# A change to a kernel

A Trainium2 kernel in raw Bass. Each change is traced through the code before it is run; then its result is given, and at the end why.

## The inputs

From the reference program:

~~~python
D_MODEL = 1024
BATCH = 1
SEQ = 512
DEPTH = 1
HG_HEADS = 4
HG_KDIM = 128
HG_VDIM = 128
HG_WIDTH = HG_HEADS * HG_KDIM
HG_CHUNK = 64
ATT_GROUPS = ((128, 1), (512, 4), (2048, 16))
ATT_HEADS_PER_GROUP = 4
ATT_HEAD_DIM = 128
N_ATT_HEADS = ATT_HEADS_PER_GROUP * len(ATT_GROUPS)
ATT_QKV_WIDTH = N_ATT_HEADS * ATT_HEAD_DIM
ATT_WIDTH = ATT_HEADS_PER_GROUP * ATT_HEAD_DIM
ATT_BLOCK = 128
ALIBI_MAX = 8.0
COL_WIDTHS = (HG_WIDTH, HG_WIDTH, HG_HEADS * HG_VDIM, HG_HEADS * HG_VDIM,
              ATT_QKV_WIDTH, ATT_QKV_WIDTH, ATT_QKV_WIDTH, D_MODEL, D_MODEL)
IN_COLS = sum(COL_WIDTHS)
D_FF = 2816
CONV_W = 3
N_MOD = 6
EPS = 1e-6
kernel_name = "hybrid_hgrn2_dilated_attn_convffn_adaln"
_drawn_inputs = setup_inputs
def setup_inputs(seed: int = 0) -> dict:
    key = jax.random.key(seed)
    ks = jax.random.split(key, 18)
    nrm = jax.random.normal
    f32 = jnp.float32
    D = D_MODEL
    return {
        "x": nrm(ks[0], (BATCH, SEQ, D), f32),
        "c": nrm(ks[1], (BATCH, D), f32),
        "w_ada": nrm(ks[2], (DEPTH, D, N_MOD * D), f32) * (0.5 * D ** -0.5),
        "b_ada": nrm(ks[3], (DEPTH, N_MOD * D), f32) * 0.01,
        "g_norm_mix": 1.0 + 0.02 * nrm(ks[4], (DEPTH, D), f32),
        "w_in": nrm(ks[5], (DEPTH, D, IN_COLS), f32) * D ** -0.5,
        "lb_logits": 0.1 * nrm(ks[6], (DEPTH + 1, HG_WIDTH), f32),
        "g_hg_norm": 1.0 + 0.02 * nrm(ks[7], (DEPTH, HG_HEADS, HG_VDIM), f32),
        "w_branch_a": nrm(ks[8], (DEPTH, HG_HEADS * HG_VDIM, D), f32) * (HG_HEADS * HG_VDIM) ** -0.5,
        "w_branch_b": nrm(ks[9], (DEPTH, ATT_WIDTH, D), f32) * ATT_WIDTH ** -0.5,
        "w_out": nrm(ks[10], (DEPTH, D, D), f32) * D ** -0.5,
        "g_norm_ffn": 1.0 + 0.02 * nrm(ks[11], (DEPTH, D), f32),
        "w_up": nrm(ks[12], (DEPTH, D, 2 * D_FF), f32) * D ** -0.5,
        "conv_w": nrm(ks[13], (DEPTH, CONV_W, D_FF), f32) * CONV_W ** -0.5,
        "conv_b": 0.01 * nrm(ks[14], (DEPTH, D_FF), f32),
        "w_down": nrm(ks[15], (DEPTH, D_FF, D), f32) * D_FF ** -0.5,
        "g_final": 1.0 + 0.02 * nrm(ks[16], (D,), f32),
    }
def setup_inputs(seed=0):
    import zlib
    import numpy as np
    out = dict(_drawn_inputs(seed))
    spreads = {}
    factors = {'b_ada': 3.143,
     'g_norm_mix': 4.412,
     'lb_logits': 8.0,
     'g_hg_norm': 7.074,
     'g_norm_ffn': 13.767,
     'conv_b': 39.059,
     'g_final': 8.287}
    for name, (base, spread) in spreads.items():
        noise = np.random.default_rng([zlib.crc32(name.encode()), seed]).standard_normal(out[name].shape)
        drawn = base * np.exp(spread * noise) if base else spread * noise
        out[name] = __import__('jax').numpy.asarray(drawn.astype(out[name].dtype))
    for name, factor in factors.items():
        out[name] = (out[name] * factor).astype(out[name].dtype)
    return out
~~~

## The kernel

This version passes the check below. Parts that the changes do not touch are left out, as marked.

~~~python
from contextlib import ExitStack
import numpy as np
import concourse.bass as bass
from concourse import mybir
F32 = mybir.dt.float32
F32R = mybir.dt.float32r
I8 = mybir.dt.int8
ALU = mybir.AluOpType
ACT = mybir.ActivationFunctionType
AX_X = mybir.AxisListType.X
P = 128
D = 1024
S = 512
KT = D // P
TT = S // P
# ... lines 16 to 24 left out
FT = D_FF // P
# ... lines 26 to 30 left out
U_HQ, U_HF, U_HI = 0, 2, 4
U_PAIR = 6
# ... lines 33 to 38 left out
U_UP = U_OUT + 4
# ... lines 40 to 48 left out
SLOT_STAT = U_PAIR + 3 * PAIRS + 2
SLOT_BC = SLOT_STAT + 3
SLOT_ROW = U_A
MOD_FIRST = 8
OUT_HALVES = ((1, 0), (2, 1), (1, 1), (2, 0), (3, 0), (3, 1))
MOD_SLOT, MOD_TWICE = 17, (19, 20, 22, 23, 26)
MOD_UNITS = {}
# ... lines 56 to 61 stand in the diff
def score_banks(p):
    return 2 if p // 2 == 0 else 1
def plan_banks():
    uses, table, turn = [0] * 8, {}, {"gemm": 0, "small": 0, "rows": 0, "start": 0, "mod1": 0, "fourth": 0, "turn": 0, "out": 0}
    def use(name, pool):
        banks = {"gemm": (0, 1, 2), "small": (3, 4, 5, 6, 7), "rows": (2,), "start": (3, 4),
                 "mod1": (5,), "fourth": (7,),
                      "turn": (4, 5, 6, 7), "out": (4, 5, 6, 7, 0, 1, 2, 3)}[pool]
        b = banks[turn[pool] % len(banks)]
        turn[pool] += 1
        table[name] = (b, uses[b])
        uses[b] += 1
    use("cT", "mod1")
# ... lines 75 to 82 stand in the diff
        if u >= 2:
            for t in range(tiles_of(u)):
                use(("g", u, t), "gemm")
        if u >= U_OUT and (u - U_OUT) % 2 == 0:
            for t in range(TT):
                use(("out", (u - U_OUT) // 2, t), "out")
        for name in small_products(u):
            use(name, "small")
    for half in range(2):
        for j in range(KT // 2):
            use(("xT2", half, j), "turn")
# ... lines 94 to 100 left out
def tiles_of(u):
    if U_PAIR <= u < U_HG:
        p, what = divmod(u - U_PAIR, 3)
# ... lines 104 to 140 left out
BANKS = plan_banks()
# ... lines 142 to 149 left out
def layer_kernel(nc, x, c, w_ada, b_ada, g_norm_mix, w_in, lb_logits, g_hg_norm, w_branch_a, w_branch_b, w_out,
                 g_norm_ffn, w_up, conv_w, conv_b, w_down, g_final, out):
    with ExitStack() as ctx:
# ... lines 153 to 156 left out
        whi = [at(f"w_hi{i}", 136 + 8 * i, [P, 2048], F32R) for i in range(2)]
        wlo = [at(f"w_lo{i}", 152 + 8 * i, [P, 2048], F32R) for i in range(2)]
# ... lines 159 to 161 left out
        h_hi = at("h_hi", 168, [P, KT, S], F32R)
        h_lo = at("h_lo", 184, [P, KT, S], F32R)
        x_in = at("x_in", 0, [P, TT, D])
        xn_in = at("xn_in", 16, [P, TT, D])
        ada = [at(f"ada{j}", 32 + 16 * j, [P, KT, 512]) for j in range(KT // 2)]
        part = at("part", 96, [P, 2, 512])
# ... lines 168 to 217 left out
        B_ADA, G_MIX, G_FFN, G_HG, LB, N_VEC = 0, 48, 56, 64, 68, 76
        off = 200.0
        def small(name, cols, rows=P, dt=F32):
# ... lines 221 to 225 left out
        ones = small("ones", P)
# ... lines 227 to 233 left out
        vec = small("vec", N_VEC)
        convc = small("convc", 88)
        mod = small("mod", 48)
# ... lines 237 to 241 left out
        a1 = small("a1", 8)
# ... lines 243 to 247 left out
        rstd = small("rstd", 12)
# ... lines 249 to 255 left out
        assert BASE + off * KB <= nc.sbuf_usable_end, off
        bank = [ctx.enter_context(nc.psum_tensor(f"bank{i}", [P, 512], F32)) for i in range(8)]
        def sem(name):
            return ctx.enter_context(nc.semaphore(name))
        full = [sem(f"bank_full{b}") for b in range(8)]
# ... lines 261 to 267 stand in the diff
        out_used = sem("out_weights_used")
# ... lines 269 to 275 stand in the diff
        part_done = sem("part_done")
        mod1_done = sem("mod1_done")
        mod2_done = sem("mod2_done")
        part_chain = [sem("part_chain0"), sem("part_chain1")]
        gf_in = sem("gf_in")
        masks_done = sem("masks_done")
        consts = sem("consts")
        dchain = sem("dve_chain")
        glast_done = sem("glast_done")
        pchain = sem("pool_chain")
        csig_done, lbd_done = sem("csig_done"), sem("lbd_done")
# ... lines 287 to 293 stand in the diff
        mean0_done = sem("mean0_done")
        h_hi_done = sem("h_hi_done")
        h_lo_done = [sem(f"h_lo{k}") for k in range(KT)]
        ssp_done = sem("ssp_done")
# ... lines 298 to 316 left out
        def claim(eng, name):
            b, n = BANKS[name]
            if n:
                eng.wait_ge(free[b], n)
            return bank[b]
        def filled(ins, name):
            ins.then_inc(full[BANKS[name][0]], 1)
        def ready(eng, name):
            b, n = BANKS[name]
            eng.wait_ge(full[b], n + 1)
            return bank[b]
        def release(ins, name):
            ins.then_inc(free[BANKS[name][0]], 1)
# ... lines 330 to 335 stand in the diff
        def h2_part(half, k):
            return h_tmp2[k // 2 % 2][:, k % 2, HALF[half]]
        def h2_low_engine(half, k):
            return k % 2
        def h2_low_count(half, k):
# ... lines 341 to 348 stand in the diff
            if u < U_HG:
                p, what = divmod(u - U_PAIR, 3)
                return cols_of(w_in, (C_AQ, C_AK, C_AV)[what] + 256 * p)
            if u < U_GA:
                return cols_of(w_in, C_HG + 256 * (u - U_HG))
            if u < U_A:
                return cols_of(w_in, C_GATES + 256 * (u - U_GA))
            if u < U_OUT:
                w, j = (w_branch_a, u - U_A) if u < U_B else (w_branch_b, u - U_B)
                return w[0][:, 512 * j:512 * j + 512].rearrange("(k p) c -> p k c", p=P)
            c, kh = divmod(u - U_OUT, 2)
            return w_out[0][512 * kh:512 * kh + 512, 512 * c:512 * c + 512].rearrange("(k p) c -> p k c", p=P)
# ... lines 361 to 364 left out
        def _(sp):
            def load_unit(u, src, slot):
                sp.wait_ge(hi_done, u - 1)
                sp.wait_ge(lo_done, u - 1)
                width = src.shape[2]
                sp.dma_start(raw[slot][:, :].rearrange("p (k c) -> p k c", c=width), src).then_inc(raw_in[slot], 16)
# ... lines 371 to 399 stand in the diff
                    load_unit(u, unit_source(u), u % 2)
                if u == U_B + 2:
                    ready(sp, ("g", U_B - 1, 3))
                    sp.wait_ge(yblo_done, HEADS)
                    sp.dma_start(x1[:, :, :], x_tok).then_inc(x_again, 16)
                    sp.dma_start(gf_row[:, :], g_final.rearrange("(a d) -> a d", a=1).broadcast_to([P, D])).then_inc(gf_in, 16)
                if u == SLOT_BC + 3:
                    sp.wait_ge(crow_done, 1)
                    sp.dma_start(wg_dram, m_row[:, :, :]).then_inc(wg_out, 16)
                    sp.wait_ge(wg_out, 16)
                    group_rows(0)
                    ready(sp, ("mod2", max(MOD_UNITS)))
                    group_rows(1)
                if SLOT_BC + 3 < u <= SLOT_BC + 5:
                    h = u - SLOT_BC - 2
                    sp.wait_ge(ybfull_done, h - 1)
# ... lines 416 to 418 left out
                for n in MOD_UNITS.get(u - 1, ()):
                    if n >= MOD_FIRST + 2:
                        sp.wait_ge(part_done, n - MOD_FIRST - 1)
                    sp.dma_start(ada2[n % 2][:, :, :], cols_of(w_ada, 256 * n)).then_inc(ada2_in[n % 2], 16)
# ... lines 423 to 431 left out
            sp.wait_ge(y_done, 1)
            sp.dma_start(out_tok[:, 0, :], x1[:, 0, :]).then_inc(out_done, 16)
            for t, half in OUT_HALVES:
                cols = slice(512 * half, 512 * half + 512)
                sp.wait_ge(y_last[t, half], 1)
                sp.dma_start(out_tok[:, t, cols], x1[:, t, cols]).then_inc(out_done, 16)
            sp.wait_ge(out_done, 16 * (1 + len(OUT_HALVES)))
        @block.gpsimd
        def _(pool):
            n_chain = [0]
            def link(ins):
                n_chain[0] += 1
                ins.then_inc(pchain, 1)
                pool.wait_ge(pchain, n_chain[0])
# ... lines 446 to 453 left out
            def inverse_root(first, n):
                cols = slice(first, first + n)
                link(pool.tensor_scalar(rstd[:, cols], ssq[:, cols], 1.0 / D, EPS, ALU.mult, ALU.add))
                pool.tensor_tensor(rstd[:, cols], rstd[:, cols], mhalf[:, 0:n], ALU.pow).then_inc(rstd_done, 1)
# ... lines 458 to 477 left out
            def low_h(k):
                pool.wait_ge(h_hi_done, k + 1)
                pool.tensor_tensor(h_lo[:, k, :], h_part(k), h_hi[:, k, :].bitcast(F32),
                                   ALU.subtract).then_inc(h_lo_done[k], 1)
# ... lines 482 to 489 left out
            def low_part(u, slot):
                pool.wait_ge(hi_done, u + 1)
# ... lines 492 to 495 left out
                ins.then_inc(lo_done, 1)
            for t in range(TT):
                pool.wait_ge(sq_done, t + 1)
                link(pool.tensor_scalar(rstd[:, t:t + 1], ssq[:, t:t + 1], 1.0 / D, EPS, ALU.mult, ALU.add))
                pool.tensor_tensor(rstd[:, t:t + 1], rstd[:, t:t + 1], mhalf[:, 0:1], ALU.pow).then_inc(first_root, 1)
            def low_share(j, u):
                cols = slice(512 * j, 512 * j + 512)
                if j < KT // 2 - 1:
                    pool.wait_ge(hi_share, 2 * j + u + 1)
                else:
                    pool.wait_ge(hi_done, u + 1)
# ... lines 507 to 520 stand in the diff
                low_part(u, u % 2)
                build_masks(levels)
            with pool.Fori(0, U_UP // 2 - 3) as i:
                low_part(2 * i + 6, 0)
                low_part(2 * i + 7, 1)
# ... lines 526 to 542 left out
            def final_weight(t, cols):
                pool.wait_ge(x2_done, 2 * t + (2 if cols.stop == D else 1))
                pool.tensor_tensor(xg[:, t, cols], x1[:, t, cols], gf_row[:, cols], ALU.mult).then_inc(xg_done, 1)
            def last_root(t):
                col = 2 * TT + t
                pool.wait_ge(mean_last, t - (TT - 2) + 1)
                pool.tensor_tensor(rstd[:, col:col + 1], ssq[:, col:col + 1], mhalf[:, 0:1], ALU.pow).then_inc(rstd_done, 1)
# ... lines 550 to 560 left out
        def _(act):
            def high_part(slot, landed):
                act.wait_ge(raw_in[slot], landed - 16)
                act.activation(whi[slot][:, :], raw[slot][:, :], ACT.Copy).then_inc(hi_done, 1)
            def unit_high(u):
# ... lines 566 to 573 left out
                elif u > 2:
                    ready(act, ("g", u - 2, tiles_of(u - 2) - 1))
                    if u == 3:
                        act.wait_ge(hi_done, 3)
                high_part(u % 2, 16 * (u // 2 + 1))
            def rows(dst, r0, src, n):
                act.dma_start(dst[r0:r0 + n, :], src).then_inc(vec_in, 16)
            rows(vec_rows, B_ADA, b_ada.rearrange("l (k p) -> (l k) p", p=P), 48)
            rows(vec_rows, G_MIX, g_norm_mix.rearrange("l (k p) -> (l k) p", p=P), 8)
            rows(vec_rows, G_FFN, g_norm_ffn.rearrange("l (k p) -> (l k) p", p=P), 8)
            rows(vec_rows, G_HG, g_hg_norm.rearrange("l h p -> (l h) p"), 4)
            rows(vec_rows, LB, lb_logits.rearrange("l (k p) -> (l k) p", p=P), 8)
            rows(conv_rows, 0, conv_w.rearrange("l j (k p) -> (l j k) p", p=P), 66)
# ... lines 587 to 604 stand in the diff
            evacuated(act, "cT")
# ... lines 606 to 617 stand in the diff
                if u == SLOT_DIAG:
                    act.wait_ge(f_done, HEADS)
                    act.activation(hp[:, :, :], hp[:, :, :], ACT.Ln).then_inc(logf_done, 1)
                if SLOT_LEVEL <= u < SLOT_LEVEL + LEVELS:
                    level_exp(u - SLOT_LEVEL)
# ... lines 623 to 636 left out
                if u == SLOT_SS + 1:
# ... lines 638 to 640 left out
                    for h in range(HEADS):
                        evacuated(act, ("ss", h))
                        act.activation(o_rs[:, h, :], o_rs[:, h, :], ACT.Exp, scale=-0.5).then_inc(rs_done, 1)
# ... lines 644 to 661 left out
                if SLOT_BC < u <= SLOT_BC + HEADS:
                    h = u - SLOT_BC - 1
                    act.wait_ge(ybfull_done, h + 1)
                    act.activation(yb_hi[:, h, :], og[:, 0, h, :], ACT.Copy).then_inc(ybhi_done, 1)
# ... lines 666 to 680 left out
            def softmax_exp(p):
                g, h0, _ = pair(p)
                for hh in range(2):
                    act.wait_ge(nmax_done, 2 * p + hh + 1)
                    at_ = 0
                    for q in range(TT):
                        n = sum(b[0] == q for b in blocks_of(p)) * P
                        col = (g * TT + q) * HEADS + h0 + hh
                        ins = act.activation(prob[:, hh, at_:at_ + n], prob[:, hh, at_:at_ + n], ACT.Exp, scale=SCALE,
                                             bias=nmax[:, col:col + 1], accum_out=ssum[:, col:col + 1])
# ... lines 691 to 707 left out
            def evacuate(u):
# ... lines 709 to 719 left out
                elif U_PAIR <= u < U_HG:
                    p, what = divmod(u - U_PAIR, 3)
# ... lines 722 to 729 left out
                elif U_HG <= u < U_GA:
# ... lines 731 to 736 left out
                    for t in range(2):
                        h = 2 * (u - U_HG) + t
                        act.wait_ge(yfull_done, h + 1)
                        act.activation(ya_hi[:, h, :], yh[:, h, :], ACT.Copy).then_inc(yahi_done, 1)
# ... lines 741 to 747 left out
                elif U_B <= u < U_OUT:
                    if u == U_B:
                        act.wait_ge(yblo_done, HEADS)
                    for t in range(4):
                        f = 4 * (u - U_B) + t
                        act.wait_ge(mfull_done, f + 1)
                        act.activation(m_hi[:, f, :], sgb[:, f, :], ACT.Copy).then_inc(mhi_done, 1)
# ... lines 755 to 774 left out
            def xn_again(t, cols):
                act.wait_ge(rstd_done, 1 + t)
                act.activation(xn_ffn[:, t, cols], x1[:, t, cols], ACT.Copy,
                               scale=rstd[:, TT + t:TT + t + 1]).then_inc(xn2_done[t], 1)
            def high_pair(half, j):
                k = 2 * j
                act.wait_ge(h2_tmp_done, half * KT // 2 + j + 1)
                act.activation(h_hi[:, k, HALF[half]], h2_part(half, k), ACT.Copy).then_inc(h2_hi_done, 1)
# ... lines 783 to 786 left out
                release(act.activation(h2_part(half, k), b[:, 256:512], ACT.Identity, scale=a2[:, k:k + 1],
                                       bias=mod[:, 24 + k:25 + k]), ("xT2", half, j))
                evacuated(act, ("xT2", half, j))
                act.activation(h_hi[:, k, HALF[half]], h2_part(half, k), ACT.Copy).then_inc(h2_hi_done, 1)
# ... lines 791 to 798 left out
            CW = convc[:, :]
            with act.Fori(0, FT // 2) as i:
                for t in range(2):
                    bk, n = BANKS[f"gate{t}"]
                    act.wait_ge(full[bk], i + (n + 1))
                    act.activation(conv[:, t, :], bank[bk][:, :], ACT.Identity,
                                   scale=CW[:, bass.ds(2 * i + (2 * FT + t), 1)],
                                   bias=CW[:, bass.ds(2 * i + (3 * FT + t), 1)]).then_inc(conv0_done, 1)
# ... lines 807 to 811 left out
                for t in range(2):
                    bk, n = BANKS[f"val{t}"]
                    act.wait_ge(free[bk], i + (n + 1))
                    act.activation(act_hi[:, bass.ds(2 * i + t, 1), :].rearrange("p a s -> p (a s)"), gelu[:, t, :],
                                   ACT.Copy).then_inc(ahi_done, 1)
# ... lines 817 to 819 left out
            def scaled_out(t, cols, landed):
                act.wait_ge(xg_done, t + 1)
                act.activation(x1[:, t, cols], xg[:, t, cols], ACT.Copy,
                               scale=rstd[:, 2 * TT + t:2 * TT + t + 1]).then_inc(landed, 1)
# ... lines 824 to 844 left out
        def _(pe):
            def mm(o, lhsT, rhs, start=True, stop=True, **kw):
                return pe.matmul(o, lhsT, rhs, start=start, stop=stop, **kw)
            def transpose(o, i):
                return pe.transpose(o, i, ident[0:i.shape[0], 0:i.shape[0]])
            pe.wait_ge(consts, 1)
            pe.wait_ge(c_in, 16)
            b = claim(pe, "cT")
            filled(transpose(b[:, 0:KT], c_rows[:, :]), "cT")
            def vector_rows():
                pe.wait_ge(vec_in, 16 * 7)
                b = claim(pe, "vec")
                transpose(b[:, 0:N_VEC], vec_rows[:, :])
                filled(transpose(b[:, N_VEC:N_VEC + 88], conv_rows[:, :]), "vec")
            def modulation(b, col, n, sums):
                pe.wait_ge(part_done, n - MOD_FIRST + 1)
                for t in range(2):
# ... lines 862 to 880 stand in the diff
            def three_passes(o, lhs, rhs, k, last_k, start=None, skip=False):
                for i, (a, bb) in enumerate(((0, 0), (0, 1), (1, 0))):
                    ins = mm(o, lhs[a], rhs[bb], start=(k == 0 and i == 0) if start is None else start and i == 0,
                             stop=k == last_k and i == 2, skip_group_check=skip)
                return ins
            def feature_tile(o, parts, c0, acts, kts=KT):
                for k in range(kts):
                    ins = three_passes(o, [w[:, k, c0:c0 + P] for w in parts], [a[:, k, :] for a in acts], k, kts - 1)
                return ins
            def token_tile(o, parts, acts, tokens, kts=range(KT)):
                for k in kts:
                    ins = three_passes(o, [tokens(a[:, k, :]) for a in acts], [w[:, k, :] for w in parts], k, KT - 1)
# ... lines 893 to 904 left out
            def first_two_tiles(u, width):
                slot = 2 if u == 2 else u % 2
                hi, lo = (w[slot][:, :].rearrange("p (k c) -> p k c", c=width) for w in (whi, wlo))
# ... lines 908 to 910 left out
                pe.wait_ge(hi_done, u + 1)
# ... lines 912 to 925 left out
                pe.wait_ge(lo_done, u + 1)
# ... lines 927 to 930 left out
            def out_products(u):
                c, kh = divmod(u - U_OUT, 2)
                parts = unit_parts(u, u % 2, 512)
# ... lines 934 to 946 left out
            def products(u):
# ... lines 948 to 956 left out
                parts = unit_parts(u, 2 if u == 2 else u % 2, width)
# ... lines 958 to 981 left out
            def small(u):
# ... lines 983 to 1016 left out
                if u == SLOT_O:
# ... lines 1018 to 1021 left out
                    for h in range(HEADS):
                        b = claim(pe, ("o", h))
                        for t in range(TT):
                            tok = slice(t * P, (t + 1) * P)
                            mm(b[:, tok], hv[:, t, h * P:(h + 1) * P], scT[:, h, tok], start=t == 0, stop=False,
                               skip_group_check=True)
# ... lines 1028 to 1037 left out
                for p in range(PAIRS):
# ... lines 1039 to 1053 left out
                    if u == s + 1:
                        for hh in range(2):
                            pe.wait_ge(prob_done, 2 * p + hh + 1)
                            bb = [claim(pe, ("T", p, hh, j)) for j in range(score_banks(p))]
# ... lines 1058 to 1063 left out
                    if u == s + 2:
# ... lines 1065 to 1070 left out
                        for hh in range(2):
# ... lines 1072 to 1075 left out
                            for n, (q, k) in enumerate(blocks):
                                first = n == 0 or blocks[n - 1][0] != q
                                last = n == len(blocks) - 1 or blocks[n + 1][0] != q
# ... lines 1079 to 1081 left out
                if u in (SLOT_STAT, SLOT_STAT + 1):
                    name, src = (("mT", nmax), ("sT", ssum))[u - SLOT_STAT]
# ... lines 1084 to 1089 left out
                if u in (SLOT_ROW, SLOT_ROW + 1):
                    w = u - SLOT_ROW
                    pe.wait_ge(gp_done, 1)
                    for i in range(2):
                        b = claim(pe, ("row", w, i))
                        for k in range(4):
                            n = 8 * w + 4 * i + k
                            ins = transpose(b[:, k * P:(k + 1) * P], gp[:, n:n + 1].broadcast_to([P, P]))
                        filled(ins, ("row", w, i))
                if u - 1 in MOD_UNITS:
                    b = claim(pe, ("mod2", u - 1))
# ... lines 1101 to 1141 stand in the diff
                small(u)
            def two_banks(name):
                return [BANKS[f"{name}{t}"] for t in range(2)]
            def up_step(bks, parts, k, cols, last):
                for t, (bk, _) in enumerate(bks):
                    ins = three_passes(bank[bk][:, cols], [a[:, k, t * P:(t + 1) * P] for a in parts],
                                       [a[:, k, cols] for a in (h_hi, h_lo)], k, KT - 1, skip=True)
                    if k == KT - 1 and last:
                        ins.then_inc(full[bk], 1)
            def up_tiles(name, half, i):
                parts = unit_parts(2 * i + U_UP + half, half, 256)
# ... lines 1153 to 1156 left out
            def first_values():
                hi, lo = (w[1][:, :].rearrange("p (k c) -> p k c", c=256) for w in (whi, wlo))
                pe.wait_ge(hi_done, U_UP + 2)
                for bk, n in two_banks("val"):
                    pe.wait_ge(free[bk], n)
                for k in range(KT):
                    for t, (bk, _) in enumerate(two_banks("val")):
                        for a in (h_hi, h_lo):
                            mm(bank[bk][:, :], hi[:, k, t * P:(t + 1) * P], a[:, k, :], k == 0 and a is h_hi, False,
                               skip_group_check=True)
                pe.wait_ge(lo_done, U_UP + 2)
                for t, (bk, _) in enumerate(two_banks("val")):
                    for k in range(KT):
                        ins = mm(bank[bk][:, :], lo[:, k, t * P:(t + 1) * P], h_hi[:, k, :], False, k == KT - 1,
                                 skip_group_check=True)
                    ins.then_inc(full[bk], 1)
            parts = unit_parts(U_UP, 0, 256)
# ... lines 1174 to 1185 left out
            for i in range(FT // 2):
                u = U_DOWN + i
                parts = unit_parts(u, u % 2, 1024)
# ... lines 1189 to 1203 left out
        def _(dve):
            n_chain = [0]
            def link(ins):
                n_chain[0] += 1
                ins.then_inc(dchain, 1)
                dve.wait_ge(dchain, n_chain[0])
            tt, ts, stt = dve.tensor_tensor, dve.tensor_scalar, dve.scalar_tensor_tensor
# ... lines 1211 to 1215 left out
            def partial_sums(unit, sums):
                for k in range(KT):
                    dst = sums if k % 2 == 0 else unit[:, 1, :]
                    sc = csilu[:, k:k + 1]
                    if k >= 2:
                        dve.wait_ge(part_chain[k % 2], n_part[k % 2])
                        ins = stt(dst, unit[:, k, :], sc, dst, ALU.mult, ALU.add)
                    else:
                        ins = ts(dst, unit[:, k, :], sc, None, ALU.mult)
                    ins.then_inc(part_chain[k % 2], 1)
                    n_part[k % 2] += 1
# ... lines 1227 to 1255 stand in the diff
                tt(h_lo[:, k, :], h_part(k), h_hi[:, k, :].bitcast(F32), ALU.subtract).then_inc(h_lo_done[k], 1)
            def low_h2(half, k):
# ... lines 1258 to 1282 stand in the diff
            link(ts(oml[:, :], lb[:, :], -1.0, 1.0, ALU.mult, ALU.add))
            def make_h2(half, k):
                b = ready(dve, ("xT2", half, k // 2))
                if k >= 4:
                    h2_low_wait(dve, half, k - 4)
                ts(h2_part(half, k), b[:, 0:256], a2[:, k:k + 1], mod[:, 24 + k:25 + k], ALU.mult, ALU.add).then_inc(h2_tmp_done, 1)
            def small_results(u):
                if u == SLOT_DIAG:
                    dve.wait_ge(consts, 2)
                    link(ts(dint[:, :], dint[:, :], 3, None, ALU.bitwise_and))
                    link(ts(dist2[:, :], dint[:, :], FAR, None, ALU.mult))
# ... lines 1294 to 1296 left out
                if u - 2 in MOD_UNITS:
# ... lines 1298 to 1304 left out
                    tt(mod[:, cols], mod[:, cols], vec[:, cols], ALU.add).then_inc(mod2_done, 1)
                if u == max(MOD_UNITS) + 2:
# ... lines 1307 to 1309 left out
                    ts(gp[:, 8:16], mod[:, 40:48], 1.0, None, ALU.add).then_inc(gp_done, 1)
# ... lines 1311 to 1371 left out
            def level_factors(j):
# ... lines 1373 to 1384 left out
                tt(v["p"][:, :, 1, :], v["p"][:, :, 1, :], total, ALU.add).then_inc(p_done, 1)
# ... lines 1386 to 1398 left out
            def softmax_max(p):
# ... lines 1400 to 1402 left out
                for hh in range(2):
# ... lines 1404 to 1430 left out
                    ts(nmax[:, cols], mx[:, 4 * hh:4 * hh + 4], -SCALE, None, ALU.mult).then_inc(nmax_done, 1)
# ... lines 1432 to 1449 left out
            def merge_groups(h):
# ... lines 1451 to 1455 left out
                tt(og[:, 0, h, :], og[:, 0, h, :], og[:, 2, h, :], ALU.add).then_inc(ybfull_done, 1)
                dve.wait_ge(ybhi_done, h + 1)
                tt(yb_lo[:, h, :], og[:, 0, h, :], yb_hi[:, h, :].bitcast(F32), ALU.subtract).then_inc(yblo_done, 1)
            def evacuate(u):
# ... lines 1460 to 1465 left out
                elif u < U_HI:
                    for t in range(2):
# ... lines 1468 to 1470 left out
                        ts(hk[:, h, :], hp[:, h, :], -1.0, 1.0, ALU.mult, ALU.add).then_inc(f_done, 1)
                elif u < U_PAIR:
                    for t in range(TT):
                        b = ready(dve, ("g", u, t))
                        c0 = 256 * (u - U_HI)
                        release(dve.tensor_copy(hv[:, t, c0:c0 + 256], b[:, 0:256]), ("g", u, t))
                elif u < U_HG:
                    p, what = divmod(u - U_PAIR, 3)
# ... lines 1479 to 1516 left out
                elif U_B <= u < U_OUT:
                    for t in range(4):
# ... lines 1519 to 1522 left out
                        tt(sgb[:, f, :], sgb[:, f, :], sga[:, f, :], ALU.add).then_inc(mfull_done, 1)
# ... lines 1524 to 1549 left out
            def mean_square(t):
                dve.wait_ge(ssp_done, TT + t + 1)
                stt(ssq[:, TT + t:TT + t + 1], ssp[:, 4 * t + 1:4 * t + 2], 1.0 / D, mean0[:, t:t + 1], ALU.mult,
                    ALU.add).then_inc(ssq_done, 1)
            def xn_again(t, cols):
                dve.wait_ge(rstd_done, 1 + t)
                ts(xn_ffn[:, t, cols], x1[:, t, cols], rstd[:, TT + t:TT + t + 1], None, ALU.mult).then_inc(xn2_done[t], 1)
# ... lines 1557 to 1594 left out
            CW = convc[:, :]
            with dve.Fori(0, FT // 2) as i:
                for t in range(2):
# ... lines 1598 to 1600 left out
                    stt(tt_, bank[bk][:, 0:S - 1], CW[:, bass.ds(2 * i + (FT + t), 1)], tt_, ALU.mult,
                        ALU.add).then_inc(tap_done, 1)
                    dve.wait_ge(tap_done, 2 * i + t + 1)
                    tt_ = conv[:, t, 2:S]
                    stt(tt_, bank[bk][:, 0:S - 2], CW[:, bass.ds(2 * i + t, 1)], tt_, ALU.mult,
                        ALU.add).then_inc(free[bk], 1)
                for t in range(2):
# ... lines 1608 to 1610 left out
                    tt(gelu[:, t, :], gelu[:, t, :], bank[bk][:, :], ALU.mult).then_inc(free[bk], 1)
                for t in range(2):
                    dve.wait_ge(ahi_done, 2 * i + t + 1)
                    hi = act_hi[:, bass.ds(2 * i + t, 1), :].rearrange("p a s -> p (a s)")
                    lo = act_lo[:, bass.ds(2 * i + t, 1), :].rearrange("p a s -> p (a s)")
                    tt(lo, gelu[:, t, :], hi.bitcast(F32), ALU.subtract).then_inc(alo_done, 1)
# ... lines 1617 to 1626 left out
            def full_mean(t):
                col = 2 * TT + t
                dve.wait_ge(sq_done, TT + 2 * t + 2)
                stt(ssq[:, col:col + 1], ssp[:, 2 * t + 1:2 * t + 2], 1.0 / D, ssq[:, col:col + 1], ALU.mult,
                    ALU.add).then_inc(mean_last, 1)
# ... lines 1632 to 1636 left out
            for t in range(TT):
                for half in range(2):
# ... lines 1639 to 1641 left out
                    tt(x1[:, t, cols], x1[:, t, cols], b[:, :], ALU.add).then_inc(x2_done, 1)
# ... lines 1643 to 1667 left out
~~~

## The check

Each version is built for the chip and then run in the instruction-level simulator with its race detector on. The run must end, and the outputs must be finite and agree with the reference within bounds. A version can fail by a data race, a semaphore race, a deadlock, NaN or inf, wrong values, a read of memory that it has not written, or a refusal by the build. The simulator fills memory that was never written with NaN and refuses most reads of bytes that still belong to an earlier tile.

## Change 1, to the kernel above

~~~diff
--- before.py
+++ after.py
@@ -56,6 +56,7 @@
 for _u in range(MOD_SLOT, MOD_SLOT + 11):
     _n = MOD_FIRST + sum(len(v) for v in MOD_UNITS.values())
     MOD_UNITS[_u] = tuple(range(_n, _n + (2 if _u in MOD_TWICE else 1)))
+MOD_GROUPS = ((0,), (1,), (2, 3), (4, 5), (6, 7))
 def pair(p):
     g = p // 2
     return g, 2 * (p % 2), ORDER[g]
@@ -75,8 +76,8 @@
     use("vec", "rows")
     for k in range(KT):
         use(("xT", 0, k), "start")
-    for j in range(KT // 2):
-        use(("mod1", j), "mod1")
+    for g in range(len(MOD_GROUPS)):
+        use(("mod1", g), "mod1")
     for u, t, pool in ((0, 0, "gemm"), (0, 1, "gemm"), (1, 0, "gemm"), (1, 1, "fourth")):
         use(("g", u, t), pool)
     for u in range(U_UP):
@@ -261,7 +262,7 @@
         free = [sem(f"bank_free{b}") for b in range(8)]
         raw_in = [sem(f"raw_in{i}") for i in range(2)]
         hi_done = sem("hi_done")
-        share_in = [sem(f"share_in{j}") for j in range(KT // 2)]
+        share_in = [[sem(f"share_in{j}_{u}") for u in range(2)] for j in range(KT // 2)]
         hi_share, lo_share = sem("hi_share"), sem("lo_share")
         lo_done = sem("lo_done")
         down_used = sem("down_used")
@@ -269,7 +270,7 @@
         x_in_s = [sem(f"x_landed{t}") for t in range(TT)]
         x_again = sem("x_again")
         c_in, vec_in = sem("c_in"), sem("vec_in")
-        ada_in = [[sem(f"ada_in{j}_{q}") for q in range(4)] for j in range(KT // 2)]
+        ada_in = [[sem(f"ada_in{g}_{q}") for q in range(4)] for g in range(len(MOD_GROUPS))]
         first_root = sem("first_root")
         pair_done = sem("ada_pair_summed")
         ada2_in = [sem(f"ada2_in{i}") for i in range(2)]
@@ -287,7 +288,7 @@
         lb_done = sem("lb_done")
         sq_done = sem("sq_done")
         rstd_done = sem("rstd_done")
-        xn_done = sem("xn_done")
+        xn_done = [sem(f"xn_done{t}") for t in range(TT)]
         xn2_done = [sem(f"xn_ffn_tile{t}") for t in range(TT)]
         h2_tmp_done, h2_hi_done = sem("h2_tmp_done"), sem("h2_hi_done")
         h2_lo_done = [[sem(f"h2_lo_{eng}_half{half}") for eng in ("dve", "pool")] for half in range(2)]
@@ -330,6 +331,9 @@
         def evacuated(eng, name):
             b, n = BANKS[name]
             eng.wait_ge(free[b], n + 1)
+        def group_columns(g):
+            k0, n = MOD_GROUPS[g][0], len(MOD_GROUPS[g]) * P
+            return ada[k0 // 2][:, :, 256 * (k0 % 2):256 * (k0 % 2) + 2 * n]
         def h_part(k):
             return h_tmp[:, k % 4, :]
         HALF = [slice(0, S // 2), slice(S // 2, S)]
@@ -341,8 +345,8 @@
             return sum(h2_low_engine(half, j) == h2_low_engine(half, k) for j in range(k + 1))
         def h2_low_wait(eng, half, k):
             eng.wait_ge(h2_lo_done[half][h2_low_engine(half, k)], h2_low_count(half, k))
-        def cols_of(w, c0):
-            return w[0][:, bass.ds(c0, 256)].rearrange("(k p) c -> p k c", p=P)
+        def cols_of(w, c0, n=256):
+            return w[0][:, bass.ds(c0, n)].rearrange("(k p) c -> p k c", p=P)
         def unit_source(u):
             if u < U_PAIR:
                 return cols_of(w_in, 256 * u)
@@ -371,29 +375,24 @@
             def group_rows(h):
                 sp.dma_start(wg[h % 2][:, :, :], wg_dram[h:h + 1].broadcast_to([P, NG, S])).then_inc(wg_in[h % 2], 16)
             sp.dma_start(c_rows[:, :], c.rearrange("b (k p) -> (b k) p", p=P)).then_inc(c_in, 16)
-            def ada_quarter(j, q):
+            def ada_quarter(g, q):
                 ks = slice(2 * q, 2 * q + 2)
+                k0, n = MOD_GROUPS[g][0], len(MOD_GROUPS[g]) * P
                 for i in range(2):
-                    sp.dma_start(ada[j][:, ks, 256 * i:256 * i + 256],
-                                 cols_of(w_ada, D * i + 256 * j)[:, ks, :]).then_inc(ada_in[j][q], 16)
+                    sp.dma_start(group_columns(g)[:, ks, n * i:n * i + n],
+                                 cols_of(w_ada, D * i + P * k0, n)[:, ks, :]).then_inc(ada_in[g][q], 16)
             def first_shares(j):
                 for u in range(2):
                     sp.dma_start(raw[u][:, 512 * j:512 * j + 512].rearrange("p (k c) -> p k c", c=256),
-                                 unit_source(u)[:, 2 * j:2 * j + 2, :]).then_inc(share_in[j], 16)
-            for q in range(4):
-                ada_quarter(0, q)
+                                 unit_source(u)[:, 2 * j:2 * j + 2, :]).then_inc(share_in[j][u], 16)
             for t in range(TT):
                 sp.dma_start(x_in[:, t, :], x_tok[:, t, :]).then_inc(x_in_s[t], 16)
-            first_shares(0)
-            for q in range(4):
-                ada_quarter(1, q)
-            for j in range(2, KT // 2):
-                ada_quarter(j, 0)
-                first_shares(j - 1)
-                for q in range(1, 4):
-                    ada_quarter(j, q)
-            first_shares(KT // 2 - 1)
-            ready(sp, ("mod1", 1))
+            for g in range(len(MOD_GROUPS)):
+                for q in range(4):
+                    ada_quarter(g, q)
+                if g != 1:
+                    first_shares(max(g - 1, 0))
+            ready(sp, ("mod1", 2))
             sp.dma_start(raw[2][:, :].rearrange("p (k c) -> p k c", c=256), unit_source(2)).then_inc(raw_in[0], 16)
             for u in range(U_UP):
                 if u >= 3:
@@ -507,14 +506,14 @@
                 pool.tensor_tensor(wlo[u][:, cols], raw[u][:, cols], whi[u][:, cols].bitcast(F32),
                                    ALU.subtract).then_inc(lo_share if j < KT // 2 - 1 else lo_done, 1)
             for j in range(KT // 2):
-                low_share(j, 0)
-                if j == 0:
-                    low_share(j, 1)
                 if j < KT // 2 - 1:
                     low_h(2 * j)
-                    low_h(2 * j + 1)
-                if j:
-                    low_share(j, 1)
+                    if j:
+                        low_h(2 * j + 1)
+                low_share(j, 0)
+                low_share(j, 1)
+                if j == 0:
+                    low_h(1)
             low_part(2, 2)
             build_distances()
             for u, levels in ((3, (0,)), (4, (1, 2)), (5, (3, 4, 5, 6))):
@@ -587,18 +586,18 @@
             rows(conv_rows, 66, conv_b.rearrange("l (k p) -> (l k) p", p=P), 22)
             b = ready(act, "cT")
             act.activation(csig[:, :], b[:, 0:KT], ACT.Sigmoid).then_inc(csig_done, 1)
-            def first_h(j):
-                act.wait_ge(mod1_done, j + 1)
-                for k in (2 * j, 2 * j + 1):
-                    b = ready(act, ("xT", 0, k))
-                    if k >= 4:
-                        act.wait_ge(h_lo_done[k - 4], 1)
-                    release(act.activation(h_part(k), b[:, :], ACT.Identity, scale=a1[:, k:k + 1],
-                                           bias=mod[:, k:k + 1]), ("xT", 0, k))
-                    evacuated(act, ("xT", 0, k))
-                    act.activation(h_hi[:, k, :], h_part(k), ACT.Copy).then_inc(h_hi_done, 1)
+            def first_h(k):
+                act.wait_ge(mod1_done, [k in g for g in MOD_GROUPS].index(True) + 1)
+                b = ready(act, ("xT", 0, k))
+                if k >= 4:
+                    act.wait_ge(h_lo_done[k - 4], 1)
+                release(act.activation(h_part(k), b[:, :], ACT.Identity, scale=a1[:, k:k + 1],
+                                       bias=mod[:, k:k + 1]), ("xT", 0, k))
+                evacuated(act, ("xT", 0, k))
+                act.activation(h_hi[:, k, :], h_part(k), ACT.Copy).then_inc(h_hi_done, 1)
             def high_share(j, u):
                 cols = slice(512 * j, 512 * j + 512)
+                act.wait_ge(share_in[j][u], 16)
                 act.activation(whi[u][:, cols], raw[u][:, cols],
                                ACT.Copy).then_inc(hi_share if j < KT // 2 - 1 else hi_done, 1)
             act.wait_ge(consts, 1)
@@ -606,12 +605,19 @@
             for t in range(TT):
                 act.wait_ge(x_in_s[t], 16)
                 act.activation(squares[:, t, :], x_in[:, t, :], ACT.Square, accum_out=ssq[:, t:t + 1]).then_inc(sq_done, 1)
+            t = TT - 1
+            act.wait_ge(first_root, TT)
+            act.activation(xn_in[:, t, :], x_in[:, t, :], ACT.Copy, scale=rstd[:, t:t + 1]).then_inc(xn_done[t], 1)
             for j in range(KT // 2):
-                act.wait_ge(share_in[j], 16 * 2)
-                high_share(j, 0)
+                if j == 0:
+                    high_share(j, 0)
+                first_h(2 * j)
+                if j:
+                    first_h(2 * j + 1)
+                    high_share(j, 0)
                 high_share(j, 1)
-                first_h(j)
                 if j == 0:
+                    first_h(1)
                     act.wait_ge(lbd_done, 1)
                     act.activation(lb[:, :], lbd[:, :], ACT.Sigmoid).then_inc(lb_done, 1)
             def small_results(u):
@@ -862,19 +868,25 @@
                     cols = slice((col + t) * P, (col + t + 1) * P)
                     ins = transpose(b[:, cols], sums[:, t * P:(t + 1) * P])
                 return ins
-            def first_modulation(j):
-                b = claim(pe, ("mod1", j))
-                pe.wait_ge(pair_done, j + 1)
-                for t in range(4):
-                    ins = mm(b[:, t:t + 1], part[:, j % 2, t * P:(t + 1) * P], ones[:, 0:1])
-                filled(ins, ("mod1", j))
+            def first_modulation(g):
+                b = claim(pe, ("mod1", g))
+                pe.wait_ge(pair_done, g + 1)
+                for t in range(2 * len(MOD_GROUPS[g])):
+                    ins = mm(b[:, t:t + 1], part[:, g % 2, t * P:(t + 1) * P], ones[:, 0:1])
+                filled(ins, ("mod1", g))
             def transposed_x(k):
                 b = claim(pe, ("xT", 0, k))
-                if k == 0:
-                    pe.wait_ge(xn_done, TT)
                 for t in range(TT):
                     ins = transpose(b[:, t * P:(t + 1) * P], xn_in[:, t, k * P:(k + 1) * P])
                 filled(ins, ("xT", 0, k))
+            def first_transposes():
+                bb = [claim(pe, ("xT", 0, k)) for k in range(2)]
+                for t in range(TT):
+                    pe.wait_ge(xn_done[t], 1)
+                    for k in range(2):
+                        ins = transpose(bb[k][:, t * P:(t + 1) * P], xn_in[:, t, k * P:(k + 1) * P])
+                        if t == TT - 1:
+                            filled(ins, ("xT", 0, k))
             def unit_parts(u, slot, width):
                 pe.wait_ge(lo_done, u + 1)
                 return [w[slot][:, :].rearrange("p (k c) -> p k c", c=width) for w in (whi, wlo)]
@@ -1101,41 +1113,65 @@
                     for i, n in enumerate(MOD_UNITS[u - 1]):
                         ins = modulation(b, 2 * i, n, part2[n % 4])
                     filled(ins, ("mod2", u - 1))
-            def growing_products(j, u):
-                if j < KT // 2 - 1:
-                    pe.wait_ge(lo_share, 2 * j + u + 1)
+            def growing_products(u, k, w, a):
+                j = k // 2
+                hi, lo = (s[u][:, :].rearrange("p (k c) -> p k c", c=256) for s in (whi, wlo))
+                if w is wlo:
+                    if j < KT // 2 - 1:
+                        pe.wait_ge(lo_share, 2 * j + u + 1)
+                    else:
+                        pe.wait_ge(lo_done, u + 1)
+                elif a is h_lo:
+                    pe.wait_ge(h_lo_done[k], 1)
                 else:
-                    pe.wait_ge(lo_done, u + 1)
-                parts = [w[u][:, :].rearrange("p (k c) -> p k c", c=256) for w in (whi, wlo)]
-                if j == 0:
-                    for t in range(2):
-                        claim(pe, ("g", u, t))
-                def both_tiles(k, w, a, stop):
-                    for t in range(2):
-                        o = bank[BANKS["g", u, t][0]]
-                        ins = mm(o[:, :], w[:, k, t * P:(t + 1) * P], a[:, k, :], k == 0 and w is parts[0] and a is h_hi, stop,
-                                 skip_group_check=True)
-                        if stop:
-                            filled(ins, ("g", u, t))
-                for k in (2 * j, 2 * j + 1):
                     pe.wait_ge(h_hi_done, k + 1)
-                    both_tiles(k, parts[0], h_hi, False)
-                    both_tiles(k, parts[1], h_hi, False)
-                    pe.wait_ge(h_lo_done[k], 1)
-                    both_tiles(k, parts[0], h_lo, k == KT - 1)
+                    if j < KT // 2 - 1:
+                        pe.wait_ge(hi_share, 2 * j + u + 1)
+                    else:
+                        pe.wait_ge(hi_done, u + 1)
+                first, last = k == 0 and w is whi and a is h_hi, k == KT - 1 and w is wlo
+                for t in range(2):
+                    o = claim(pe, ("g", u, t)) if first else bank[BANKS["g", u, t][0]]
+                    ins = mm(o[:, :], (lo if w is wlo else hi)[:, k, t * P:(t + 1) * P], a[:, k, :], first, last,
+                             skip_group_check=True)
+                    if last:
+                        filled(ins, ("g", u, t))
+            high, h_low, w_low = (whi, h_hi), (whi, h_lo), (wlo, h_hi)
             vector_rows()
+            first_transposes()
             first_modulation(0)
-            for k in range(2):
+            for u in range(2):
+                growing_products(u, 0, *high)
+            first_modulation(1)
+            for u in range(2):
+                growing_products(u, 0, *h_low)
+            for u in range(2):
+                growing_products(u, 0, *w_low)
+            for u in range(2):
+                growing_products(u, 1, *high)
+            for k in (2, 3):
                 transposed_x(k)
-            for j in range(KT // 2):
-                if j:
-                    first_modulation(j)
-                    growing_products(j - 1, 1)
-                growing_products(j, 0)
-                if j < KT // 2 - 1:
-                    for k in (2 * j + 2, 2 * j + 3):
-                        transposed_x(k)
-            growing_products(KT // 2 - 1, 1)
+            for what in (h_low, w_low):
+                for u in range(2):
+                    growing_products(u, 1, *what)
+            first_modulation(2)
+            for g in (2, 3):
+                for k in MOD_GROUPS[g]:
+                    for u in range(2):
+                        growing_products(u, k, *high)
+                for k in MOD_GROUPS[g + 1]:
+                    transposed_x(k)
+                for k in MOD_GROUPS[g]:
+                    for u in range(2):
+                        growing_products(u, k, *h_low)
+                first_modulation(g + 1)
+                for u in range(2):
+                    for k in MOD_GROUPS[g]:
+                        growing_products(u, k, *w_low)
+            for u in range(2):
+                for what in (high, h_low, w_low):
+                    for k in MOD_GROUPS[-1]:
+                        growing_products(u, k, *what)
             for u in range(U_UP):
                 if u >= 2:
                     products(u)
@@ -1227,29 +1263,32 @@
                 for i in range(2):
                     dve.wait_ge(part_chain[i], n_part[i])
                 tt(sums, sums, unit[:, 1, :], ALU.add).then_inc(part_done, 1)
-            def pair_sums(j, ks=range(KT)):
-                acc = bank[6][:, :]
-                if j and ks[0] == 0:
-                    dve.wait_ge(pair_done, j)
-                if j >= 2 and ks[0] == 0:
-                    ready(dve, ("mod1", j - 2))
-                for k in ks:
+            def group_sums(g):
+                n = 2 * len(MOD_GROUPS[g]) * P
+                acc = bank[6][:, 0:n]
+                if g:
+                    dve.wait_ge(pair_done, g)
+                if g >= 2:
+                    ready(dve, ("mod1", g - 2))
+                for k in range(KT):
                     if k % 2 == 0:
-                        dve.wait_ge(ada_in[j][k // 2], 16 * 2)
+                        dve.wait_ge(ada_in[g][k // 2], 16 * 2)
                     sc = csilu[:, k:k + 1]
+                    src = group_columns(g)[:, k, :]
                     if k == 0:
-                        link(ts(acc, ada[j][:, k, :], sc, None, ALU.mult))
+                        link(ts(acc, src, sc, None, ALU.mult))
                     elif k < KT - 1:
-                        link(stt(acc, ada[j][:, k, :], sc, acc, ALU.mult, ALU.add))
+                        link(stt(acc, src, sc, acc, ALU.mult, ALU.add))
                     else:
-                        stt(part[:, j % 2, :], ada[j][:, k, :], sc, acc, ALU.mult, ALU.add).then_inc(pair_done, 1)
-            def modulated(j):
-                b = ready(dve, ("mod1", j))
-                cols, scales = slice(2 * j, 2 * j + 2), slice(KT + 2 * j, KT + 2 * j + 2)
-                tt(mod[:, cols], b[:, 0:2], vec[:, B_ADA + 2 * j:B_ADA + 2 * j + 2], ALU.add)
-                release(tt(mod[:, scales], b[:, 2:4], vec[:, B_ADA + KT + 2 * j:B_ADA + KT + 2 * j + 2], ALU.add), ("mod1", j))
-                evacuated(dve, ("mod1", j))
-                stt(a1[:, cols], mod[:, scales], 1.0, vec[:, G_MIX + 2 * j:G_MIX + 2 * j + 2], ALU.add,
+                        stt(part[:, g % 2, 0:n], src, sc, acc, ALU.mult, ALU.add).then_inc(pair_done, 1)
+            def modulated(g):
+                b = ready(dve, ("mod1", g))
+                k0, n = MOD_GROUPS[g][0], len(MOD_GROUPS[g])
+                cols, scales = slice(k0, k0 + n), slice(KT + k0, KT + k0 + n)
+                tt(mod[:, cols], b[:, 0:n], vec[:, B_ADA + k0:B_ADA + k0 + n], ALU.add)
+                release(tt(mod[:, scales], b[:, n:2 * n], vec[:, B_ADA + KT + k0:B_ADA + KT + k0 + n], ALU.add), ("mod1", g))
+                evacuated(dve, ("mod1", g))
+                stt(a1[:, cols], mod[:, scales], 1.0, vec[:, G_MIX + k0:G_MIX + k0 + n], ALU.add,
                     ALU.mult).then_inc(mod1_done, 1)
             def low_h(k):
                 dve.wait_ge(h_hi_done, k + 1)
@@ -1258,25 +1297,23 @@
                 dve.wait_ge(h2_hi_done, half * KT + k + 1)
                 tt(h_lo[:, k, HALF[half]], h2_part(half, k), h_hi[:, k, HALF[half]].bitcast(F32),
                    ALU.subtract).then_inc(h2_lo_done[half][0], 1)
-            pair_sums(0)
+            def scaled_x(t):
+                dve.wait_ge(first_root, t + 1)
+                dve.wait_ge(x_in_s[t], 16)
+                ts(xn_in[:, t, :], x_in[:, t, :], rstd[:, t:t + 1], None, ALU.mult).then_inc(xn_done[t], 1)
+            scaled_x(0)
             b = ready(dve, "vec")
             link(dve.tensor_copy(vec[:, :], b[:, 0:N_VEC]))
             release(dve.tensor_copy(convc[:, :], b[:, N_VEC:N_VEC + 88]), "vec")
             tt(lbd[:, :], vec[:, LB:LB + 4], vec[:, LB + 4:LB + 8], ALU.subtract).then_inc(lbd_done, 1)
-            modulated(0)
-            for t in range(TT):
-                dve.wait_ge(first_root, t + 1)
-                dve.wait_ge(x_in_s[t], 16)
-                ts(xn_in[:, t, :], x_in[:, t, :], rstd[:, t:t + 1], None, ALU.mult).then_inc(xn_done, 1)
-            for j in range(1, KT // 2):
-                pair_sums(j, range(2))
-                if j > 1:
-                    modulated(j - 1)
-                pair_sums(j, range(2, KT))
-            modulated(KT // 2 - 1)
+            for t in range(1, TT - 1):
+                scaled_x(t)
+            for g in range(len(MOD_GROUPS)):
+                group_sums(g)
+                modulated(g)
             for k in (KT - 2, KT - 1):
                 low_h(k)
-            ready(dve, ("mod1", 2))
+            ready(dve, ("mod1", 3))
             dve.wait_ge(raw_in[0], 16)
             dve.tensor_copy(whi[2][:, :], raw[2][:, :]).then_inc(hi_done, 1)
             dve.wait_ge(lb_done, 1)
~~~

### Trace

1. The hunks, in order.
 - `MOD_GROUPS` is new, with five groups.
 - `plan_banks` takes five uses of bank 5 for `mod1`, after `cT`.
 - `share_in` becomes `[j][u]`, `ada_in` is indexed by group, and `xn_done` is one semaphore per token tile.
 - `group_columns` and `cols_of(w, c0, n)` slice `ada` and `w_ada`.
 - SP: x loads come first, then ada quarters per group with shares between. The `raw[2]` load now waits on `("mod1", 2)`.
 - Pool: a new order of `low_h` and `low_share`.
 - ACT: `first_h` per k, one wait per share, `xn_in` tile 3 scaled on ACT, and `first_h` before `high_share` for j≥1.
 - PE: `first_modulation(g)`, `first_transposes`, and `growing_products(u, k, w, a)` in a new order.
 - DVE: `group_sums`, `modulated`, `scaled_x`, and a wait on `("mod1", 3)` before `whi[2]` is written.

2. Are the group shapes right? For g=0, k0=0 and n=128, so the columns are `ada[0]` 0:256. For g=1 they are `ada[0]` 256:512. For g=2, k0=2 and n=256, giving `ada[1]` 0:512; g=4 gives `ada[3]`. `ada_quarter` writes shift columns at n·0 and scale columns at n·1, from `w_ada` columns P·k0 and D+P·k0. Each (g,q) semaphore gets two increments of 16, and DVE waits for 32. PE makes 2·len columns; `modulated` reads `b[:, 0:n]` as shift and `b[:, n:2*n]` as scale. These agree.

3. Is `part` overwritten too early? `part[:, g % 2, 0:n]` at g=2 reuses half 0. `ready(dve, ("mod1", g - 2))` waits for the PE matmuls of g-2, and `modulated(g-1)` stands before it as well. `acc` in bank 6 is guarded by `pair_done >= g`. Closed by these waits.

4. Bank 5: `cT` is use 0 and `mod1` g is use g+1. Each is claimed once by PE, released once by `modulated`, and `evacuated` follows. Counts agree.

5. `xn_done[t]`: tiles 0, 1, 2 come from `scaled_x` on DVE and tile 3 from ACT after `first_root >= 4`. Every root precedes its reader, and `x_in_s[3]` was waited for on ACT in the square loop. `first_transposes` waits for all four before finishing; later `transposed_x` calls on PE rely on those waits. Banks 3 and 4 are claimed once each, and `filled` is called at t=3 for both.

6. Does the start deadlock? DVE does `scaled_x(0)`, needing ACT squares and the Pool root, then `vec`, which PE fills first. PE `first_modulation(0)` needs `pair_done` 1, from DVE. `growing_products(u, 0, *high)` needs `h_hi_done` 1 and `hi_share` 1 and 2. ACT runs `high_share(0,0)`, `first_h(0)`, `high_share(0,1)`, then `first_h(1)`, which needs `mod1_done` 2. PE reaches `first_modulation(1)` without needing `first_h(1)`. Bank 2 for `("g",1,0)` waits for the `vec` release, already issued on DVE.

7. A middle trip, g=2. PE high for k=2 needs `h_hi_done` 3 and `hi_share` 3 and 4; ACT j=1 runs `first_h(2)`, `first_h(3)`, `high_share(1,0)`, `high_share(1,1)`. xT 2 and 3 were transposed before `first_modulation(2)`. `transposed_x(4)`, `(5)` need banks 3 and 4 released by `first_h(2)`, `(3)`. Pool gives `h_lo_done[2]`, `[3]`, then `lo_share` 3 and 4. `first_h(4)` waits for `h_lo_done[0]`, which is early. No cycle here.

8. Last trip, j=3. ACT is now `first_h(6)`, `first_h(7)`, `high_share(3, 0)`, `high_share(3, 1)`; the last two increment `hi_done`. The removed code ran `high_share(j, 0)`, `high_share(j, 1)`, then `first_h(j)`. DVE also increments `hi_done`: `dve.tensor_copy(whi[2][:, :], raw[2][:, :]).then_inc(hi_done, 1)`. Can the DVE increment come before ACT's two?

9. What DVE waits on before that copy: `modulated(4)`, hence PE `first_modulation(4)`; `low_h(6)` and `low_h(7)` with `h_hi_done` 7 and 8; `ready(dve, ("mod1", 3))`; `raw_in[0] >= 16`. In the old order `h_hi_done` 8 came from an ACT instruction after both `high_share(3, ·)`, and ACT is strict FIFO as the Trainium skill's TensorE page states, so ACT's increments came first. In the new order `h_hi_done` 8 comes from `first_h(7)`, ahead of them. That edge is gone.

10. Does another wait restore it? `first_modulation(4)` is issued in PE's g=3 trip, after products of k=4 and 5, which need only `hi_share` 5 and 6 and `lo_share`; no `hi_done` wait precedes it. `raw_in[0]` comes from the `raw[2]` load, issued by SP after `ready(sp, ("mod1", 2))`. SP issues it after `first_shares(3)`, but `raw_in[0]` says nothing of ACT's copies in `high_share(3, u)`. ACT may still be running `high_share(3, 0)` or `high_share(3, 1)` while DVE finishes its copy. Nothing orders DVE's increment behind ACT's.

11. Who waits on the low counts? PE, for k=6 and 7: `pe.wait_ge(hi_done, u + 1)`, values 1 and 2. Pool `low_share(3, u)`: `pool.wait_ge(hi_done, u + 1)`, the same. With DVE's increment first, `hi_done >= 1` passes while `whi[0]` columns 1536:2048 are unwritten, and PE or Pool reads them. Even where timing is kind (ACT needs about two 512-column copies, DVE two subtractions and a 2048-column copy), the same wait can be met by different increments. The later `if u == 3: act.wait_ge(hi_done, 3)` on ACT does not help waits of 1 and 2.

12. Remaining places. `hi_share` is ACT only and `lo_share` and `lo_done` Pool only, so their counts name a definite producer. For `whi[2]`, `ada[2]` and `ada[3]` readers are DVE itself, and `part` half 0 of g=4 has been read by PE once `modulated(4)` passes. The placement of `raw[2]`, `whi[2]` and `wlo[2]` stands in lines left out, but `("mod1", 2)` and `("mod1", 3)` cover the same ada columns as the old 1 and 2. PSUM accumulation starts once per tile and bank, with `first` at k=0, high, and `last` at k=7, `wlo`; for each u, `w_low` of k=7 is issued last. Fine.

13. Weighing. Shapes, banks and slot order hold, and no cycle appears. The fault is `hi_done`: DVE's unit-2 increment lost its order behind ACT's unit-0 and unit-1 increments, so waits for 1 and 2 are ambiguous. In the likely timing the values stay right, so the forecast is that the race detector reports a semaphore race; a data race on `whi[0]` is the second face of it.

Verdict before the run: it fails with a semaphore race (chance of passing: 9 in 100).

### Result

The version failed with a semaphore race.

~~~text
SemaphoreRace: PE (I-1595) waits for semaphore $118 hi_done >= 1, which can be met by Activation (I-777) (incremented it to 1) and also by DVE (I-5736) (incremented it to 3): on hardware the wait may pass after either.
~~~

## Trying a fix

Steps 8 to 11 already found this fault: PE's I-1595 waits for `hi_done >= 1`, Activation's I-777 supplies count 1, and DVE's I-5736, the `whi[2]` copy counted as 3, lacks the old order behind ACT's unit-0 and unit-1 increments. The copy must wait for both.

~~~diff
--- before.py
+++ after.py
@@ -1315,4 +1315,5 @@
                 low_h(k)
             ready(dve, ("mod1", 3))
+            dve.wait_ge(hi_done, 2)
             dve.wait_ge(raw_in[0], 16)
             dve.tensor_copy(whi[2][:, :], raw[2][:, :]).then_inc(hi_done, 1)
~~~

`dve.wait_ge(hi_done, 2)` puts the DVE increment after both ACT increments, so the waits for 1 and 2 on PE and Pool, and SP's wait for 2, name fixed producers. ACT's last two shares need their DMAs and earlier `first_h` calls, whose DVE inputs precede this wait, so no cycle appears. No count or space changes. A second fault in the reordered start, or an overlap in left-out placements, is the remaining risk. Chance of passing: 88 in 100.

The patched version passed the check.

The pass confirms that `dve.wait_ge(hi_done, 2)` removes the reported race in the simulator and brings no deadlock; the patched version was not run on a chip. It cures the fault by restoring the lost order. It keeps the whole change and gives up one overlap: the `whi[2]` copy can no longer run before ACT's last two shares finish. The printed lines show no other place to mend.

## Why change 1 failed

The rule behind the message: an increment that a wait for at least a count did not count is safe when it is ordered after the wait, or after the increments that the wait counted; it races only when it is ordered after neither. DVE's increment of `hi_done` was ordered after neither. Before the change, the ACT instruction that brings `h_hi_done` to 8 stood behind both last shares in ACT's queue, so DVE's wait for 8 covered their increments. A chip could be harmed (not run): if ACT is still running its last two shares when DVE increments `hi_done`, PE or Pool could read columns of `whi[0]` before ACT writes them.

The trace in hindsight. The forecast before the first run was right, and steps 8 to 11 decided it. One detail of step 10 is false: in the g=3 trip, before `first_modulation(4)`, PE issues the high and `h_low` products of k=4 and 5, which wait on `hi_share` 5 and 6, `h_hi_done` and `h_lo_done`; their `w_low` products, which wait on `lo_share`, come after it. The step's conclusion, that no `hi_done` wait precedes it, stands. In step 4 the release by `modulated` holds for the `mod1` uses of bank 5 only; `modulated` does not release `cT`, whose release stands in left-out lines. The message names PE's wait; Pool's like wait in step 11 is not named. The patched version's pass bears out in the simulator that shapes, banks and slot order (steps 2 to 7 and 12) hold. Step 12's placement of `raw[2]`, `whi[2]` and `wlo[2]` rested on left-out lines. The `whi[0]` data race of step 13 is the same fault.

To carry over. When instructions are reordered on one engine, list every semaphore that two engines increment and check that the later engine's increment is still ordered behind the earlier engine's, or behind every wait that does not count it; an edge carried by another semaphore may have depended on the old issue order.
